# A change to a kernel

A Trainium2 kernel in raw Bass. Each change is traced through the code before it is run; then its result is given, and at the end why.

## The inputs

From the reference program:

~~~python
D_MODEL = 1024
BATCH = 1
SEQ = 512
DEPTH = 1
DEC_BATCH = 1
DEC_SEQ = 32
PAST_LEN = 128
CHUNK = 64
CONV_WIDTH = 31
D_CONV = D_MODEL
D_GMLP = D_MODEL
GMLP_CHUNK = 128
GMLP_GROUPS = 8
GMLP_GROUP_DIM = D_GMLP // GMLP_GROUPS
N_GROUPS = 4
EXPERTS_PER_GROUP = 8
N_EXPERTS = N_GROUPS * EXPERTS_PER_GROUP
TOP_K = 2
D_EXPERT = D_MODEL // 4
D_IN = 2 * D_CONV + 2 * D_GMLP + 2 * D_MODEL
EPS = 1e-6
kernel_name = "hybrid_conv_gmlp_hmoe_stream_step"
_drawn_inputs = setup_inputs
def setup_inputs(seed: int = 0) -> dict:
    key = jax.random.key(seed)
    ks = jax.random.split(key, 40)
    f32 = jnp.float32
    nrm = lambda k, shape, s: jax.random.normal(k, shape, f32) * s
    L = DEPTH
    return {
        "x_prompt": nrm(ks[0], (BATCH, SEQ, D_MODEL), 1.0),
        "x_sample": nrm(ks[1], (DEC_BATCH, DEC_SEQ, D_MODEL), 1.0),
        "cache_conv": nrm(ks[2], (L, DEC_BATCH, CONV_WIDTH - 1, D_CONV), 1.0),
        "c_prompt": nrm(ks[3], (BATCH, D_MODEL), 1.0),
        "c_sample": nrm(ks[4], (DEC_BATCH, D_MODEL), 1.0),
        "w_ada": nrm(ks[5], (L, D_MODEL, 6 * D_MODEL), 0.5 * D_MODEL ** -0.5),
        "b_ada": nrm(ks[6], (L, 6 * D_MODEL), 0.02),
        "g_norm1": 1.0 + nrm(ks[7], (L, D_MODEL), 0.02),
        "g_norm2": 1.0 + nrm(ks[8], (L, D_MODEL), 0.02),
        "w_in": nrm(ks[9], (L, D_MODEL, D_IN), D_MODEL ** -0.5),
        "b_in": nrm(ks[10], (L, D_IN), 0.02),
        "conv_w": nrm(ks[11], (L, CONV_WIDTH, D_CONV), CONV_WIDTH ** -0.5),
        "conv_b": nrm(ks[12], (L, D_CONV), 0.02),
        "ln_g": 1.0 + nrm(ks[13], (L, D_CONV), 0.02),
        "ln_b": nrm(ks[14], (L, D_CONV), 0.02),
        "w_a": nrm(ks[15], (L, D_CONV, D_MODEL), D_CONV ** -0.5),
        "v_ln_g": 1.0 + nrm(ks[16], (L, D_GMLP), 0.02),
        "v_ln_b": nrm(ks[17], (L, D_GMLP), 0.02),
        "w_s": nrm(ks[18], (L, GMLP_GROUPS, GMLP_CHUNK, GMLP_CHUNK), GMLP_CHUNK ** -0.5),
        "b_s": 1.0 + nrm(ks[19], (L, GMLP_GROUPS, GMLP_CHUNK), 0.1),
        "w_b": nrm(ks[20], (L, D_GMLP, D_MODEL), D_GMLP ** -0.5),
        "w_o": nrm(ks[21], (L, D_MODEL, D_MODEL), D_MODEL ** -0.5),
        "w_rg": nrm(ks[22], (L, D_MODEL, N_GROUPS), D_MODEL ** -0.5),
        "b_rg": nrm(ks[23], (L, N_GROUPS), 0.01),
        "w_re": nrm(ks[24], (L, D_MODEL, N_EXPERTS), D_MODEL ** -0.5),
        "b_re": nrm(ks[25], (L, N_EXPERTS), 0.01),
        "w_gate": nrm(ks[26], (L, N_EXPERTS, D_MODEL, D_EXPERT), D_MODEL ** -0.5),
        "w_up": nrm(ks[27], (L, N_EXPERTS, D_MODEL, D_EXPERT), D_MODEL ** -0.5),
        "w_down": nrm(ks[28], (L, N_EXPERTS, D_EXPERT, D_MODEL), D_EXPERT ** -0.5),
        "g_final": 1.0 + nrm(ks[29], (D_MODEL,), 0.02),
        "w_ada_f": nrm(ks[30], (D_MODEL, 2 * D_MODEL), 0.5 * D_MODEL ** -0.5),
        "b_ada_f": nrm(ks[31], (2 * D_MODEL,), 0.02),
    }
def setup_inputs(seed=0):
    import zlib
    import numpy as np
    out = dict(_drawn_inputs(seed))
    spreads = {}
    factors = {'g_norm2': 5.136,
     'b_in': 2.748,
     'conv_b': 8.0,
     'ln_g': 8.0,
     'ln_b': 8.0,
     'v_ln_g': 2.842,
     'v_ln_b': 2.873,
     'b_s': 4.05,
     'b_rg': 8.0,
     'b_re': 8.0,
     'g_final': 8.306,
     'b_ada_f': 2.812}
    for name, (base, spread) in spreads.items():
        noise = np.random.default_rng([zlib.crc32(name.encode()), seed]).standard_normal(out[name].shape)
        drawn = base * np.exp(spread * noise) if base else spread * noise
        out[name] = __import__('jax').numpy.asarray(drawn.astype(out[name].dtype))
    for name, factor in factors.items():
        out[name] = (out[name] * factor).astype(out[name].dtype)
    return out
~~~

## The kernel

This version passes the check below. Parts that the changes do not touch are left out, as marked.

~~~python
from contextlib import ExitStack
import numpy as np
import concourse.bass as bass
from concourse import mybir
F32 = mybir.dt.float32
F32R = mybir.dt.float32r
I32 = mybir.dt.int32
BF16 = mybir.dt.bfloat16
U32 = mybir.dt.uint32
ALU = mybir.AluOpType
ACT = mybir.ActivationFunctionType
AX = mybir.AxisListType.X
ds = bass.ds
P = 128
D = 1024
KT = D // P
NPROMPT, NSAMPLE = 512, 32
T = NPROMPT + NSAMPLE
TT = 5
WIDTH = [P, P, P, P, NSAMPLE]
H = T // 2
TAPS = 31
HIST = TAPS - 1
FULL = T + 2 * HIST
CONV = FULL - HIST
CH = CONV // 2
SAMPLE0 = NPROMPT + HIST
EPS = 1e-6
NG, EPG, NE = 4, 8, 32
DE = 256
SLOTS = 128
CAP = SLOTS // 2
OVER = 18
UNITS = NE + OVER
OWN = NE // 2
TILES = UNITS // 2
ALWAYS = OWN + 3
STEPS = T // CAP
NLOG = NG + NE
BLK = 512
NMOD = 8 * D
O_X, O_H, O_A, O_C, O_S, O_U, O_V, O_W = 0, 5120, 9472, 14304, 18896, 23248, 27600, 32720
# ... lines 43 to 46 left out
def build(nc, a, y_out, hist_p_out, hist_s_out, v_out):
    with ExitStack() as ctx:
        def sb(name, shape, dt=F32):
            return ctx.enter_context(nc.sbuf_tensor(name, shape, dt))
        def sem(name):
            return ctx.enter_context(nc.semaphore(name))
        PS = ctx.enter_context(nc.psum_tensor("PS", [P, 8, 512], F32))
        def split_parts(name, at, *dims):
            n = 1
            for d in dims:
                n *= d
            with ExitStack() as place:
                if at:
                    place.enter_context(nc.sbuf_tensor(f"{name}_before", [P, at], F32))
                r = place.enter_context(nc.sbuf_tensor(name, [P, n], F32R))[:, :]
            if len(dims) == 2:
                return r.rearrange("p (a b) -> p a b", b=dims[1])
            return r.rearrange("p (a b c) -> p a b c", b=dims[1], c=dims[2])
# ... lines 65 to 70 stand in the diff
            for d in dims:
                n *= d
            v = arena[:, at:at + n]
            if len(dims) == 2:
                v = v.rearrange("p (a b) -> p a b", b=dims[1])
            if len(dims) == 3:
                v = v.rearrange("p (a b c) -> p a b c", b=dims[1], c=dims[2])
            return v
        x = view(O_X, TT, D)
        hT = view(O_H, KT, T)
        aF = view(O_A, KT, FULL)
        cv = view(O_C, KT, CONV)
        aT = view(O_C, KT, CONV)
        uT = view(O_U, KT, T)
        v = view(O_V, TT, D)
        mT = view(O_V, KT, T)
        sq = view(O_V, KT, CONV)
        W = [view(O_W + 4096 * s, KT, BLK) for s in range(2)]
        WP = [view(O_W + 4096 * s, 4, KT, P) for s in range(2)]
        gB, gA = view(O_H, KT, T), view(O_A, KT, T)
        before = view(O_U + 2560, P)
# ... lines 92 to 95 left out
        W1 = [view(at, KT, BLK) for at in (O_V, O_C, O_W, O_W + 4096)]
        mod1 = view(O_S, 4 * BLK)
# ... lines 98 to 116 left out
            n = 1
            for d in dims:
                n *= d
            r = view(at_w[0], *dims)
            at_w[0] += n
            return r
        ident = sb("ident", [P, P])
        meanm = sb("meanm", [P, P])
        beforeB = sb("beforeB", [P, P], BF16)
# ... lines 126 to 132 stand in the diff
        bvb, vgb, vbb = (vecs[:, 1024 * n:1024 * (n + 1)] for n in (1, 2, 3))
        h2T = vecs[:, :].rearrange("p (k t) -> p k t", t=T)
        AW = [vecs[:, 0:KT * BLK].rearrange("p (k n) -> p k n", n=BLK), view(O_S, KT, BLK)]
        afb = [vecs[:, D * s:D * (s + 1)] for s in range(2)]
        shfb = [vecs[:, D * (2 + s):D * (3 + s)] for s in range(2)]
        wsT = sb("wsT", [P, KT, P])
        tmp = sb("tmp", [P, 4, CONV])
        tmp2 = tmp[:, :, :].rearrange("p (a b) t -> p a (b t)", b=2)
        mg, sqj = tmp2[:, 0, 0:D], tmp2[:, 1, 0:D]
        histR = tmp2[:, 1, 0:D]
        rstdc = sb("rstdc", [P, CONV])
        parts = [rstdc[:, 0:BLK], view(O_V + KT * T, BLK)]
        VT = sb("VT", [P, 360])
        S1 = sb("S1", [P, 2, KT])
        c16 = sb("c16", [16, P])
        brow = sb("brow", [2, 2, BLK])
        mrow = sb("mrow", [2, 2, BLK])
        ss = sb("ss", [P, 8])
        sd = sb("sd", [P, 8])
        rs = sb("rs", [P, 8])
        vsd = sb("vsd", [P, 8])
        bn = sb("bn", [P, 2, 6])
        mv = sb("mv", [P, TT, 2])
        wr = sb("wr", [P, KT, NLOG])
        brb = sb("brb", [P, NLOG])
        tokI = sb("tokI", [SLOTS, TILES], U32)
        pairI = sb("pairI", [SLOTS, TILES], U32)
        wslot = sb("wslot", [SLOTS, TILES])
        over_expert = sb("over_expert", [1, OVER + 1], I32)
        gidx = [sb(f"gidx{b}", [SLOTS, 1], U32) for b in range(2)]
        sidx = [sb(f"sidx{b}", [SLOTS, 1], U32) for b in range(2)]
        COL_CB, COL_BIN, COL_LG, COL_LB, COL_G1, COL_MOD = 248, 256, 304, 312, 320, 328
        mod = nc.dram_tensor("mod", (2, NMOD), F32, kind="Internal").ap()
        h2d = nc.dram_tensor("h2d", (T, D), F32, kind="Internal").ap()
        pairs = nc.dram_tensor("pairs", (2 * T, D), F32, kind="Internal").ap()
        consts = sem("consts")
        c_in, x_in, vec_in, bc_in, rt_in = (sem(n) for n in ("c_in", "x_in", "vec_in", "bc_in", "rt_in"))
        ws_in, cache_in, ws_masked = sem("ws_in"), sem("cache_in"), sem("ws_masked")
        c_silu, x_sq, x_sd = sem("c_silu"), sem("x_sq"), sem("x_sd")
# ... lines 172 to 177 stand in the diff
        mod_in = [sem("mod_in0"), sem("mod_in1")]
        bias_in = [sem("bias_in0"), sem("bias_in1")]
        mod_ps, mod_copied, mod_picked = sem("mod_ps"), sem("mod_copied"), sem("mod_picked")
        mod_added = sem("mod_added")
        mod_stored = [sem("mod_stored0"), sem("mod_stored1")]
        loads_begun, turns_begun, gathers_begun, scatters_begun = (sem(n) for n in ("loads_begun", "turns_begun", "gathers_begun", "scatters_begun"))
        ada1_in = [sem(f"ada1_in{n}") for n in range(4)]
        ada1_bias_in, ada1_ready, mod1_ps = (sem(n) for n in ("ada1_bias_in", "ada1_ready", "mod1_ps"))
        xt_ps, xt_copied, s1_ready = (sem(n) for n in ("xt_ps", "xt_copied", "s1_ready"))
        h_even, h_odd = sem("h_even"), sem("h_odd")
        ws_ps, ws_copied = sem("ws_ps"), sem("ws_copied")
        g_high, g_split = sem("g_high"), sem("g_split")
        gw_high, gw_split = sem("gw_high"), sem("gw_split")
        dve_step = sem("dve_step")
        act_step = sem("act_step")
        aF_written = sem("aF_written")
        conv_step = sem("conv_step")
# ... lines 195 to 198 left out
        centred, squared, c_std, c_normed, a_ready = (sem(n) for n in ("centred", "squared", "c_std", "c_normed", "a_ready"))
# ... lines 200 to 217 left out
        OHs = sb("OHs", [P, TT, NE], BF16)
        iotaI = sb("iotaI", [P, SLOTS], I32)
        iota = sb("iota", [P, SLOTS])
        tokidI = sb("tokidI", [P, TT], I32)
        tokid = sb("tokid", [P, TT])
        valid = sb("valid", [P, TT])
        steps = sb("steps", [P, STEPS])
# ... lines 225 to 234 left out
        OH = table(2, TT, NE)
        rank = table(2, TT)
        cmp = table(NE, STEPS)
# ... lines 238 to 241 left out
        q8 = table(2 * TT, STEPS)
        rev = table(1, EPG)
        q = table(2, TT)
        tile = table(2, TT)
        off = table(2, TT)
        TOH = table(2 * TT, UNITS)
        FOH = table(2 * TT, CAP)
        R = table(2 * TT, 2 * 3 * TILES)
        un = table(TILES)
# ... lines 251 to 257 stand in the diff
        def col(i, c):
            return slice(c, c + 1) if i is None else ds(i + c, 1)
        def slot(t):
            return (t + 1) % 2
        def tiles(eng, first, last, step, peeled=0):
            peeled += (last + 1 - first - peeled) % 2
            for t in range(first, first + peeled):
                step(None, t, slot(t))
            first += peeled
            if first <= last:
# ... lines 268 to 279 left out
        NB = 12
        V_ORDER = [(0, 0), (1, 0), None, (2, 0), (3, 0), (0, 1), (1, 1), (2, 1), (3, 1)]
        V_BANK = [0, 1, 2, 4, 5, 0, 1, 2, 3]
        w_ada = a["w_ada"][0].rearrange("(k p) n -> p k n", p=P)
        w_adaf = a["w_ada_f"].rearrange("(k p) n -> p k n", p=P)
# ... lines 285 to 291 left out
        b_adaf = a["b_ada_f"].rearrange("(o n) -> o n", o=1)
        @block.sync
        def _(sp):
            for n in range(4):
                sp.dma_start(W1[n], w_ada[:, :, n * BLK:(n + 1) * BLK]).then_inc(ada1_in[n], 16)
                if n == 0:
                    for t in range(4):
                        sp.dma_start(x[:, t, :], a["x_prompt"][0, t * P:(t + 1) * P, :]).then_inc(x_in, 16)
                    sp.dma_start(x[0:NSAMPLE, 4, :], a["x_sample"][0]).then_inc(x_in, 16)
                    sp.dma_start(mod1[0:2, :], a["b_ada"][:, 0:4 * BLK].to_broadcast([2, 4 * BLK])).then_inc(ada1_bias_in, 16)
            def half_load(n, src, col0):
                sp.wait_ge(w_used, n - 1)
                for m in range(2):
                    sp.dma_start(W[n % 2][:, 4 * m:4 * m + 4, :], src[:, 4 * m:4 * m + 4, col0:col0 + BLK]).then_inc(w_full[n % 2], 16)
# ... lines 306 to 311 left out
            for n in range(2):
                half_load(U_V + n, w_in, 3 * D + n * BLK)
            for n in range(4):
                unit_load(U_U + n, [2 * D + (2 * n + m) * P for m in range(2)])
            for n in range(8):
                c0 = 5 * D if n < 4 else 4 * D
                unit_load(U_G + n, [c0 + (2 * (n % 4) + m) * P for m in range(2)])
            for n, (src, c0) in enumerate(((w_b, 0), (w_b, BLK))):
                half_load(U_YB + n, src, c0)
            for t in range(4):
                sp.dma_start(x[:, t, :], a["x_prompt"][0, t * P:(t + 1) * P, :]).then_inc(x2_in, 16)
            sp.dma_start(x[0:NSAMPLE, 4, :], a["x_sample"][0]).then_inc(x2_in, 16)
            for n, (src, c0) in enumerate(((w_a, 0), (w_a, BLK), (w_o, 0), (w_o, BLK))):
                half_load(U_YA + n, src, c0)
# ... lines 326 to 329 left out
            for s, rows in ((0, P), (1, NSAMPLE)):
                g_rows = P if s == 0 else 2 * NSAMPLE
                sp.dma_start(g1b[s][0:g_rows, :], mod_vec(2, g_rows, s)).then_inc(mb_in, 16)
                sp.dma_start(a2b[s][0:rows, :], mod_vec(4, rows, s)).then_inc(mb_in, 16)
            sp.wait_ge(mod_added, NB)
            sp.dma_start(gn2b, a["g_norm2"].to_broadcast([P, D])).then_inc(mb2_in, 16)
            sp.wait_ge(dve_drained, KT + NGATE)
            for s, rows in ((0, P), (1, NSAMPLE)):
# ... lines 338 to 352 left out
            def owner(i, t, h):
                at = 2 * (t - 1 - OWN) + h
                at = slice(at, at + 1) if i is None else ds(i * 2 + at, 1)
                e = sp.value_load(over_expert[0:1, at], min_val=0, max_val=NE - 1)
# ... lines 357 to 374 left out
            for s, rows in ((0, P), (1, NSAMPLE)):
# ... lines 376 to 380 left out
            for t in range(TT):
                for k in range(2):
                    sp.dma_start(pair_rows[k][0:WIDTH[t], t, :], pairs[k * T + t * P:k * T + t * P + WIDTH[t], :]).then_inc(pair_in[t], 16)
# ... lines 384 to 390 left out
        def _(pe):
            def product(bank, tile_w, act, first=False):
                for k in range(KT):
                    if first:
                        pe.wait_ge(h_odd if k % 2 else h_even, 2 * (k // 2 + 1))
                    for h in range(2):
                        last = pe.matmul(PS[:, bank + h, 0:H], tile_w[:, k, :], act[:, k, h * H:(h + 1) * H],
                                         start=(k == 0), stop=(k == KT - 1))
                return last
            pe.wait_ge(consts, NCONST)
# ... lines 401 to 409 left out
            def turn_x(t):
                w = WIDTH[t]
                bank = 6 if t % 2 == 0 else 2
# ... lines 413 to 415 left out
                for j in range(KT):
                    last = pe.transpose(PS[:, bank + j // 4, (j % 4) * P:(j % 4) * P + w],
# ... lines 418 to 443 left out
            for n in range(2 * KT):
                last = pe.transpose(PS[:, 3, 2 * n:2 * n + 2], mod1[0:2, n * P:(n + 1) * P], ident[0:2, 0:2])
            last.then_inc(mod1_ps, 1)
            pe.wait_ge(ws_copied, 1)
            def product_split(bank, w_high, w_low, act_high, act_low):
                for k in range(KT):
                    for n, (w, part) in enumerate(((w_high, act_high), (w_high, act_low), (w_low, act_high))):
                        for h in range(2):
                            last = pe.matmul(PS[:, bank + h, 0:H], w[:, k, :], part[:, k, h * H:(h + 1) * H],
# ... lines 453 to 455 left out
                b = n % 2
                full(pe, U_A + n)
                pe.wait_ge(act_drained, Q_A + n - 1)
                for m in range(2):
                    last = product(4 * b + 2 * m, WP[b][:, m], hT, first=(n == 0))
                last.then_inc(w_used, 1)
            def histories(first):
                for j in range(KT):
                    last = pe.transpose(PS[0:HIST, 6 + j // 4, (j % 4) * P:(j % 4 + 1) * P], aF[:, j, first:first + HIST], ident[:, :])
# ... lines 465 to 476 stand in the diff
                            last = pe.matmul(PS[NSAMPLE * hf:NSAMPLE * (hf + 1), bank + hf, :], hT[:, k, NPROMPT:T], W[hf][:, k, :],
                                             start=False, stop=(k == KT - 1))
                else:
# ... lines 480 to 486 stand in the diff
            pe.wait_ge(v_gelu, 10)
            for n in range(4):
                b = n % 2
                full(pe, U_U + n)
                pe.wait_ge(act_drained, Q_U + n - 1)
                for m in range(2):
                    last = product(4 * b + 2 * m, WP[b][:, m], hT)
                last.then_inc(w_used, 1)
            def gate(j):
# ... lines 496 to 498 left out
                    pe.wait_ge(gate_drained, j - 1)
                last = product_split(2 * m, wH2[q % 2][:, m], wL2[q % 2][:, m], gH, gL)
                last.then_inc(gate_ps if m == 0 else w_used, 1)
            def mix(h):
                b = h % 2
                if h >= 2:
                    pe.wait_ge(dve_drained, h - 1)
                for t in range(4):
                    pe.matmul(PS[:, 4 + 2 * b, t * P:(t + 1) * P], v[:, t, h * P:(h + 1) * P], wsT[:, h, :], start=True, stop=True)
# ... lines 508 to 517 stand in the diff
            pe.wait_ge(act_drained, Q_U + 4)
            pe.wait_ge(aF_written, 4 + 2 * KT)
            histories(NPROMPT)
# ... lines 521 to 529 stand in the diff
                if h == 0:
                    pe.wait_ge(v_norm, TT)
                mix(h)
                if h == 0:
                    pe.wait_ge(centred, KT)
                mix(h + 1)
# ... lines 536 to 544 stand in the diff
                b = m % 2
                pe.wait_ge(mod_in[b], 16 * (m // 2 + 1))
                if m >= 2:
                    pe.wait_ge(mod_copied, m - 1)
                for k in range(KT):
                    q = k % 4
                    last = pe.matmul(PS[NSAMPLE * q:NSAMPLE * (q + 1), 4 + b, :], cT32[:, k, :], AW[b][:, k, :], start=(k < 4), stop=(k >= 4))
                last.then_inc(mod_ps, 1)
            def pick_mod(m):
                b = m % 2
# ... lines 555 to 562 left out
            for j in range(NGATE):
# ... lines 564 to 572 left out
                if 3 <= j < 3 + NB:
                    ada(j - 3)
                if 4 <= j < 4 + NB:
# ... lines 576 to 578 left out
            pe.wait_ge(mod_added, NB)
            def project(t, hf):
                if t < 4:
                    for k in range(KT):
                        last = pe.matmul(PS[:, (2 * t + hf) % 8, :], mT[:, k, t * P:(t + 1) * P], W[hf][:, k, :],
                                         start=(k == 0), stop=(k == KT - 1))
                    last.then_inc(o_ps, 1)
            def project_sample():
                pe.wait_ge(o_drained, 2)
                for k in range(KT):
                    for hf in range(2):
                        last = pe.matmul(PS[NSAMPLE * hf:NSAMPLE * (hf + 1), hf, :], mT[:, k, NPROMPT:T], W[hf][:, k, :],
                                         start=(k == 0), stop=(k == KT - 1))
                last.then_inc(w_used, 2)
            def turn_h2(t):
                bank = H2_BANK[t]
# ... lines 595 to 597 left out
                for j in range(KT):
                    last = pe.transpose(PS[:, bank + j // 4, (j % 4) * P:(j % 4) * P + WIDTH[t]],
# ... lines 600 to 629 left out
            for t in range(TT):
                for s in range(t + 1):
                    pe.matmul(PS[:, 1, t * NE:(t + 1) * NE], beforeB[:, :] if s == t else onesB[:, :], OHs[:, s, :],
                              start=(s == 0), stop=(s == t))
            for s in range(TT):
                last = pe.matmul(PS[:, 1, TT * NE:(TT + 1) * NE], onesB[:, :], OHs[:, s, :], start=(s == 0), stop=(s == TT - 1))
# ... lines 636 to 667 left out
            def down(i, t, b):
                pe.wait_ge(wd_full[b], cnt(i, t, 16, 16 * (1 - b)))
                pe.wait_ge(het_ready, cnt(i, t))
                for hf in range(2):
                    for k in range(2):
                        for h in range(2):
                            last = pe.matmul(PS[h * CAP:(h + 1) * CAP, 4 + 2 * b + hf, :], heT[:, k, h * CAP:(h + 1) * CAP],
                                             WD[b][h][:, k, hf * 512:(hf + 1) * 512], start=(k == 0), stop=(k == 1))
# ... lines 676 to 696 left out
        def _(act):
# ... lines 698 to 703 left out
            act.dma_start(VR[0:TAPS * KT - P, 1, :], taps[P:TAPS * KT, :]).then_inc(vec_in, 16)
            def rows(name):
                return a[name].rearrange("o (j p) -> (o j) p", p=P)
            act.dma_start(VR[TAPS * KT - P:P, 1, :], rows("conv_b")).then_inc(vec_in, 16)
# ... lines 708 to 714 left out
            act.wait_ge(consts, NCONST)
# ... lines 716 to 720 left out
            act.activation(sd[:, 0:TT], ss[:, 0:TT], ACT.Sqrt, bias=eps[:, :], scale=1.0 / D).then_inc(x_sd, 1)
            act.dma_start(vecs[:, 0:D], a["b_s"].rearrange("o h t -> o (h t)").to_broadcast([P, D])).then_inc(bc_in, 16)
            act.dma_start(bvb, a["b_in"][:, 3 * D:4 * D].to_broadcast([P, D])).then_inc(bc_in, 16)
            act.dma_start(vgb, a["v_ln_g"].to_broadcast([P, D])).then_inc(bc_in, 16)
            act.dma_start(vbb, a["v_ln_b"].to_broadcast([P, D])).then_inc(bc_in, 16)
# ... lines 726 to 733 left out
            for j in range(1, KT, 2):
                for s, (c0, c1) in enumerate(((0, NPROMPT), (NPROMPT, T))):
                    act.activation(hT[:, j, c0:c1], hT[:, j, c0:c1], ACT.Identity, scale=S1[:, s, j:j + 1],
                                   bias=VT[:, COL_MOD + 2 * j + s:COL_MOD + 2 * j + s + 1]).then_inc(h_odd, 1)
            def two(ap):
                return ap.rearrange("p (h t) -> p h t", h=2)
            act.wait_ge(start_dr, 3)
            act.wait_ge(aF_written, 4)
            for n in range(KT):
                b = 4 * (n % 2)
                act.wait_ge(w_used, U_A + n + 1)
                for bank, c0, w, at in ((b, 0, H, HIST), (b + 1, 0, NPROMPT - H, HIST + H), (b + 1, NPROMPT - H, NSAMPLE, 2 * HIST + NPROMPT)):
                    act.activation(aF[:, n, at:at + w], PS[:, bank, c0:c0 + w], ACT.Identity, bias=VT[:, COL_BIN + n:COL_BIN + n + 1]).then_inc(glu_ready, 1)
                act.activation(two(cv[:, n, 0:T]), PS[:, b + 2:b + 4, 0:H], ACT.Sigmoid,
# ... lines 748 to 753 stand in the diff
                act.wait_ge(hist_ps, n + 1)
                if n:
                    act.wait_ge(hist_stored, 16)
                act.activation(histR[0:HIST, :], PS[0:HIST, 6:8, :].rearrange("p b c -> p (b c)"), ACT.Copy).then_inc(hist_copied, 1)
                act.wait_ge(hist_copied, n + 1)
                act.dma_start(dst, histR[0:HIST, :]).then_inc(hist_stored, 16)
            for g, (what, bank) in enumerate(zip(V_ORDER, V_BANK)):
                if g in (4, 8):
                    act.wait_ge(w_used, U_V + 1 + g // 8)
                else:
                    act.wait_ge(v_ps, g + 1 if g < 4 else g)
                for hf in (0, 1) if g == 2 else (what[1],):
                    src = PS[NSAMPLE * hf:NSAMPLE * (hf + 1), bank + hf, :] if g == 2 else PS[:, bank, :]
                    t = 4 if g == 2 else what[0]
                    act.activation(v[0:WIDTH[t], t, hf * 512:(hf + 1) * 512], src, ACT.Gelu_apprx_tanh).then_inc(v_gelu, 1)
# ... lines 769 to 772 left out
            for n in range(4):
                b = n % 2
                act.wait_ge(w_used, U_U + n + 1)
                for m in range(2):
                    j = 2 * n + m
                    last = act.activation(two(uT[:, j, :]), PS[:, 4 * b + 2 * m:4 * b + 2 * m + 2, 0:H], ACT.Gelu_apprx_tanh,
                                          bias=VT[:, COL_BIN + 2 * KT + j:COL_BIN + 2 * KT + j + 1])
# ... lines 780 to 782 left out
            def gate(j):
# ... lines 784 to 788 left out
                act.activation(two(dst[:, j % KT, :]), PS[:, 2 * (j % 2):2 * (j % 2) + 2, 0:H], ACT.Sigmoid,
                               bias=VT[:, c:c + 1]).then_inc(gate_drained, 1)
# ... lines 791 to 794 left out
            act.activation(vsd[:, 0:4], mv[:, 0:4, 1], ACT.Sqrt, bias=eps[:, :])
            act.activation(vsd[0:NSAMPLE, 4:5], mv[0:NSAMPLE, 4, 1:2], ACT.Sqrt, bias=eps[0:NSAMPLE, :]).then_inc(v_sd, 1)
# ... lines 797 to 803 left out
            act.wait_ge(conv_step, TAPS * KT)
# ... lines 805 to 810 left out
            act.activation(two(rstdc[:, :]), PS[:, 4:6, 0:CH], ACT.Sqrt, bias=eps[:, :]).then_inc(c_std, 1)
            for half in range(2):
                gate(KT + 4 + half)
                for j in range(4 * half, 4 * half + 4):
                    act.wait_ge(c_normed, j + 1)
                    for at, n, first in ((0, NPROMPT, 0), (NPROMPT, NSAMPLE, SAMPLE0)):
                        act.activation(aT[:, j, at:at + n], cv[:, j, first:first + n], ACT.Silu,
                                       bias=VT[:, COL_LB + j:COL_LB + j + 1], scale=VT[:, COL_LG + j:COL_LG + j + 1]).then_inc(a_ready, 1)
            gate(NGATE - 2)
            gate(NGATE - 1)
            for m in range(NB):
                act.wait_ge(mod_ps, m + 1)
# ... lines 823 to 831 left out
            def deviation(t, done, summed, signal, scratch):
# ... lines 833 to 836 left out
                act.activation(sd[0:w, t:t + 1], ss[0:w, t:t + 1], ACT.Sqrt, bias=eps[0:w, :], scale=1.0 / D).then_inc(signal, 1)
# ... lines 838 to 857 left out
            def load_d(i, t, b):
                for h in range(2):
                    at = 2 * (t - 1) + h
                    if at < NE:
                        e = slice(at, at + 1) if i is None else ds(i * 2 + at, 1)
                    else:
                        at -= NE
                        at = slice(at, at + 1) if i is None else ds(i * 2 + at, 1)
                        e = ds(act.value_load(over_expert[0:1, at], min_val=0, max_val=NE - 1), 1)
# ... lines 867 to 872 left out
            def expert_tiles(first, last, groups):
# ... lines 874 to 876 left out
                at = first + 1
                for end, peeled in groups:
                    tiles(act, at, end, expert_tile, peeled)
                    at = end + 1
# ... lines 881 to 892 left out
        def _(dve):
            steps_done = [0]
            def then(ins):
                steps_done[0] += 1
                ins.then_inc(dve_step, 1)
                dve.wait_ge(dve_step, steps_done[0])
            def soon(ins):
                steps_done[0] += 1
                ins.then_inc(dve_step, 1)
# ... lines 902 to 905 left out
            dve.wait_ge(consts, NCONST)
# ... lines 907 to 911 left out
            soon(dve.tensor_reduce(pick[:, :], ident[:, :].rearrange("p (q c) -> p c q", c=NSAMPLE)[:, 0:2, :], AX, ALU.add))
# ... lines 913 to 919 left out
            def copy_x(t):
                w = WIDTH[t]
                bank = 6 if t % 2 == 0 else 2
                dve.wait_ge(xt_ps, t + 1)
                dve.tensor_copy(hT[:, :, t * P:t * P + w], rows_of(PS[:, bank:bank + 2, :], w)).then_inc(xt_copied, 1)
            def add_ada1(n):
                cols = slice(n * BLK, (n + 1) * BLK)
                dve.wait_ge(w_used, n + 1)
                dve.tensor_tensor(mod1[0:2, cols], PS[0:2, ADA1_BANK[n], :], mod1[0:2, cols], ALU.add).then_inc(ada1_ready, 1)
# ... lines 929 to 950 left out
            for s in range(2):
                ins = dve.scalar_tensor_tensor(out=S1[:, s, :], in0=VT[:, COL_MOD + 2 * KT + s:COL_MOD + 4 * KT:2], scalar=1.0,
                                               in1=VT[:, COL_G1:COL_G1 + KT], op0=ALU.add, op1=ALU.mult)
                if s == 0:
                    then(ins)
            ins.then_inc(s1_ready, 1)
            dve.wait_ge(s1_ready, 1)
            dve.wait_ge(xt_copied, TT)
            for j in range(0, KT, 2):
# ... lines 960 to 965 stand in the diff
                i = half * 2
                dve.wait_ge(act_drained, i + (Q_A + 2))
                dve.wait_ge(glu_ready, i * 3 + 6)
                for b in range(2):
                    for at, w, first in ((HIST, NPROMPT, 0), (2 * HIST + NPROMPT, NSAMPLE, NPROMPT)):
                        dve.tensor_tensor(tile_of(aF, i + b, at, w), tile_of(aF, i + b, at, w), tile_of(cv, i + b, first, w),
                                          ALU.mult).then_inc(aF_written, 1)
                dve.wait_ge(aF_written, i * 2 + 8)
                for k in range(TAPS):
                    for b in range(2):
                        total, src = tile_of(cv, i + b, 0, CONV), tile_of(aF, i + b, k, CONV)
                        tap = VT[:, ds(i + (k * KT + b), 1)]
                        if k == 0:
                            dve.tensor_scalar(total, src, tap, VT[:, ds(i + (COL_CB + b), 1)], ALU.mult, ALU.add).then_inc(conv_step, 1)
# ... lines 980 to 985 stand in the diff
            dve.wait_ge(bc_in, 64)
            for t in range(TT):
                w = WIDTH[t]
                dve.wait_ge(v_gelu, 7 + t if t < 4 else 4)
                for hf in range(2):
                    then(dve.bn_stats(bn[0:w, hf, :], v[0:w, t, hf * 512:(hf + 1) * 512]))
                last = dve.bn_aggr(mv[0:w, t, :], bn[0:w, :, :].rearrange("p a b -> p (a b)"))
                if t < TT - 1:
                    then(last)
# ... lines 995 to 997 left out
            for t in (3, 4, 0, 1, 2):
                w = WIDTH[t]
                vt = v[0:w, t, :]
                ins = dve.tensor_scalar(vt, vt, mv[0:w, t, 0:1], vsd[0:w, t:t + 1], ALU.subtract, ALU.mult)
                if t >= 3:
                    ins.then_inc(v_scaled, 1)
                    continue
                then(ins)
# ... lines 1006 to 1008 left out
            for j in range(KT):
                dve.tensor_tensor(two(cv[:, j, :]), two(cv[:, j, :]), PS[:, 6:8, 0:CH], ALU.subtract).then_inc(centred, 1)
            dve.wait_ge(act_drained, Q_U + 4)
            dve.wait_ge(hist_stored, 32)
            for h in range(KT):
                b = h % 2
                dve.wait_ge(mix_ps, h + 1)
                if h >= 2:
                    dve.wait_ge(gated, h - 1)
                dve.tensor_tensor(tmp[:, b, 0:NPROMPT].rearrange("p (c t) -> p c t", t=P),
                                  PS[:, 4 + 2 * b, :].rearrange("p (c t) -> p c t", t=P),
                                  bsb[:, h:h + 1, :].to_broadcast([P, 4, P]), ALU.add).then_inc(mix_added, 1)
                dve.tensor_tensor(tmp[:, b, NPROMPT:T], PS[:, 5 + 2 * b, 0:NSAMPLE], bsb[:, h, 0:NSAMPLE], ALU.add).then_inc(dve_drained, 1)
# ... lines 1022 to 1031 stand in the diff
                b, n = j % 2, U_YB + j // 4
                m_j = two(mT[:, j % KT, :])
                if j % 4 == 3:
                    dve.wait_ge(w_used, n + 1)
                else:
                    dve.wait_ge(y_ps, 3 * (j // 4) + j % 4 + 1)
                y = PS[:, 2 * b:2 * b + 2, 0:H]
                if j < KT:
                    dve.tensor_tensor(m_j, y, two(gB[:, j, :]), ALU.mult).then_inc(dve_drained, 1)
                else:
                    if j >= KT + 2:
                        dve.wait_ge(merged, j - KT - 1)
                    dve.tensor_tensor(two(tmp[:, 2 + b, 0:T]), y, two(gA[:, j - KT, :]), ALU.mult).then_inc(dve_drained, 1)
                    dve.wait_ge(dve_drained, KT + j + 1)
                    dve.tensor_tensor(m_j, m_j, two(tmp[:, 2 + b, 0:T]), ALU.add).then_inc(merged, 1)
# ... lines 1047 to 1055 left out
            for j in range(NGATE):
                merge(j)
                if 4 <= j < 4 + NB:
# ... lines 1059 to 1062 left out
            for s, rows in ((0, P), (1, NSAMPLE)):
                then(dve.scalar_tensor_tensor(out=a2b[s][0:rows, :], in0=a2b[s][0:rows, :], scalar=1.0, in1=gn2b[0:rows, :],
                                              op0=ALU.add, op1=ALU.mult))
            for t in range(TT):
                w, s = WIDTH[t], t // 4
                for hf in range(2):
                    if t < 4:
                        dve.wait_ge(o_ps, (1, 3, 2, 4)[2 * t + hf] if t < 2 else 2 * t + hf + 1)
                    else:
                        dve.wait_ge(w_used, U_O + 2)
                    cols, r0 = slice(hf * 512, (hf + 1) * 512), NSAMPLE if (t, hf) == (4, 1) else 0
                    dve.tensor_tensor(mg[0:w, cols], PS[r0:r0 + w, (2 * t + hf) % 8, :], g1b[s][r0:r0 + w, cols], ALU.mult).then_inc(o_drained, 1)
# ... lines 1075 to 1094 left out
            for k in range(2):
                soon(dve.tensor_copy(vals[:, 0, k, :], tokid[:, :]))
                soon(dve.tensor_scalar(vals[:, 1, k, :], tokid[:, :], 1.0, float(k * T + 1), ALU.mult, ALU.add))
# ... lines 1098 to 1103 left out
            then(dve.tensor_tensor(lg[0:NSAMPLE, 4, :], PS[0:NSAMPLE, 4, 4 * NLOG:5 * NLOG], brb[0:NSAMPLE, :], ALU.add))
            groups = lg[:, :, 0:NG]
            first_one(one_g, groups, NG, mx[:, 0, :])
            soon(dve.tensor_tensor(diffs[:, :, 0:NG], groups, wide(mx[:, 0, :].unsqueeze(2), P, TT, NG), ALU.subtract))
# ... lines 1108 to 1117 left out
            dve.tensor_tensor(diffs[:, :, NG], mx[:, 2, :], mx[:, 1, :], ALU.subtract).then_inc(log_ready, 1)
            then(dve.tensor_tensor(one_g, one_g, wide(valid[:, :].unsqueeze(2), P, TT, NG), ALU.mult))
            for g in range(NG):
                for k in range(2):
                    ins = dve.tensor_tensor(OH[:, k, :, g * EPG:(g + 1) * EPG], one_e[:, k], wide(one_g[:, :, g:g + 1], P, TT, EPG), ALU.mult)
                    (then if (g, k) == (NG - 1, 1) else soon)(ins)
# ... lines 1124 to 1140 left out
            then(dve.tensor_tensor(cmp, wide(PS[:, 1, TT * NE:(TT + 1) * NE].unsqueeze(2), P, NE, STEPS),
                                   wide(steps[:, :].unsqueeze(1), P, NE, STEPS), ALU.is_gt))
            soon(dve.tensor_reduce(cum[:, 0, NE:2 * NE], cmp, AX, ALU.add))
            then(dve.tensor_reduce(flat["rank"], prod, AX, ALU.add))
            at, step = 0, 1
            while step < NE:
                then(dve.tensor_tensor(cum[:, 1 - at, NE:2 * NE], cum[:, at, NE:2 * NE], cum[:, at, NE - step:2 * NE - step], ALU.add))
                at, step = 1 - at, 2 * step
            upto, before_it = cum[:, at, NE:2 * NE], cum[:, at, NE - 1:2 * NE - 1]
            dot(flat["ovs"], before_it)
            then(dve.tensor_tensor(q8, wide(flat["rank"].unsqueeze(2), P, 2 * TT, STEPS), wide(steps[:, :].unsqueeze(1), P, 2 * TT, STEPS), ALU.is_ge))
# ... lines 1152 to 1154 left out
            soon(dve.scalar_tensor_tensor(out=flat["ovs"], in0=flat["ovs"], scalar=float(NE - 1), in1=flat["eid"], op0=ALU.add, op1=ALU.subtract))
# ... lines 1156 to 1161 left out
            for n in range(3):
                what = vals[:, n].rearrange("p k t -> p (k t)")
                for h in range(2):
                    at = (3 * h + n) * TILES
                    last = dve.tensor_tensor(R[:, :, at:at + TILES], TOH[:, :, h::2], wide(what.unsqueeze(2), P, 2 * TT, TILES), ALU.mult)
# ... lines 1167 to 1180 left out
            dve.wait_ge(dve_step, steps_done[0])
# ... lines 1182 to 1214 left out
            for s, rows in ((0, P), (1, NSAMPLE)):
# ... lines 1216 to 1235 left out
        def _(pool):
            pool.memset(cT32[:, :, :], 0.0).then_inc(consts, 1)
            pool.memset(ident[:, :], 0.0).then_inc(consts, 1)
            pool.memset(before, 1.0).then_inc(consts, 1)
            pool.memset(valid[:, :], 1.0).then_inc(consts, 1)
            pool.wait_ge(consts, 4)
            pool.affine_select(out=ident[:, :], in_=ident[:, :], compare_op=ALU.not_equal, fill=1.0, base=0,
                               pattern=[[-1, P]], channel_multiplier=1).then_inc(consts, 1)
            pool.affine_select(out=before, in_=before, compare_op=ALU.is_gt, fill=0.0, base=0,
                               pattern=[[1, P]], channel_multiplier=-1).then_inc(consts, 1)
            pool.affine_select(out=valid[:, :], in_=valid[:, :], compare_op=ALU.is_gt, fill=0.0, base=T,
                               pattern=[[-P, TT]], channel_multiplier=-1).then_inc(consts, 1)
            pool.iota(iotaI[:, :], pattern=[[1, SLOTS]], base=0, channel_multiplier=0).then_inc(consts, 1)
# ... lines 1249 to 1255 stand in the diff
            for m in range(STEPS):
                pool.memset(steps[:, m:m + 1], float(CAP * (m + 1))).then_inc(consts, 1)
            pool.memset(aF[:, :, 0:HIST], 0.0).then_inc(aF_written, 4)
            pool.wait_ge(ws_in, 16)
            for h in range(KT):
                pool.affine_select(out=wsR[:, h, :], in_=wsR[:, h, :], compare_op=ALU.is_ge, fill=0.0, base=0,
                                   pattern=[[-1, P]], channel_multiplier=1).then_inc(ws_masked, 1)
            def low_gate(q):
                for m in range(2):
                    pool.wait_ge(gw_high, 2 * q + m + 1)
                    pool.tensor_tensor(wL2[q % 2][:, m], WP[q % 2][:, m], wH2[q % 2][:, m], ALU.subtract).then_inc(gw_split, 1)
            low_gate(0)
            low_gate(1)
            pool.wait_ge(bc_in, 64)
# ... lines 1270 to 1272 left out
                pool.tensor_tensor(vt, vt, vgb[0:WIDTH[t], :], ALU.mult).then_inc(v_gained, 1)
                pool.wait_ge(v_gained, t - 2)
                pool.tensor_tensor(vt, vt, vbb[0:WIDTH[t], :], ALU.add).then_inc(v_norm, 1)
            pool.wait_ge(v_norm, TT)
            pool.dma_start(v_out, v[0:NSAMPLE, 4, :]).then_inc(v_stored, 16)
            low_gate(2)
            low_gate(3)
            pool.wait_ge(mix_ps, KT)
            pool.wait_ge(v_stored, 16)
# ... lines 1282 to 1303 stand in the diff
            last_token, last_pair = pool.to_reg(T - 1), pool.to_reg(2 * T - 1)
            def gather(i, t, b):
                if t >= 3:
                    pool.wait_ge(t_ps, cnt(i, t, 1, -2))
                pool.tensor_copy(gidx[b][:, :], tokI[:, col(i, t - 1)]).then_inc(g_idx, 1)
                pool.wait_ge(g_idx, cnt(i, t))
                pool.sem_inc(gathers_begun)
                pool.indirect_dma_start(out=G[:, b, :], out_offset=None, in_=h2d,
                                        in_offset=bass.IndirectOffsetOnAxis(ap=gidx[b][:, 0:1], axis=0),
# ... lines 1313 to 1344 left out
_INS = ["x_prompt", "x_sample", "cache_conv", "c_prompt", "c_sample", "w_ada", "b_ada", "g_norm1", "g_norm2",
        "w_in", "b_in", "conv_w", "conv_b", "ln_g", "ln_b", "w_a", "v_ln_g", "v_ln_b", "w_s", "b_s", "w_b", "w_o",
        "w_rg", "b_rg", "w_re", "b_re", "w_gate", "w_up", "w_down", "g_final", "w_ada_f", "b_ada_f"]
def kernel(**inputs):
# ... lines 1349 to 1354 left out
    outs = [nc.dram_tensor(name, shape, F32, kind="ExternalOutput").ap() for name, shape in
            (("y", (T, D)), ("hist_prompt", (HIST, D)), ("hist_sample", (HIST, D)), ("v_rows", (NSAMPLE, D)))]
# ... lines 1357 to 1359 left out
    return (y[:NPROMPT].reshape(1, NPROMPT, D), y[NPROMPT:].reshape(1, NSAMPLE, D),
            r["hist_prompt"].reshape(1, 1, HIST, D), r["hist_sample"].reshape(1, 1, HIST, D),
            r["v_rows"].reshape(1, 1, NSAMPLE, D))
~~~

## The check

Each version is built for the chip and then run in the instruction-level simulator with its race detector on. The run must end, and the outputs must be finite and agree with the reference within bounds. A version can fail by a data race, a semaphore race, a deadlock, NaN or inf, wrong values, a read of memory that it has not written, or a refusal by the build. The simulator fills memory that was never written with NaN and refuses most reads of bytes that still belong to an earlier tile.

## Change 1, to the kernel above

~~~diff
--- before.py
+++ after.py
@@ -65,6 +65,11 @@
         gH, gL = split_parts("gH", O_S, KT, T), split_parts("gL", O_X, KT, T)
         wH2 = [split_parts(f"wH2{s}", O_W + 4096 * s + 2048, 2, KT, P) for s in range(2)]
         wL2 = [split_parts(f"wL2{s}", O_W + 4096 * s, 2, KT, P) for s in range(2)]
+        def halves_of(at, n):
+            with ExitStack() as place:
+                place.enter_context(nc.sbuf_tensor("b3_before", [P, at], F32))
+                return place.enter_context(nc.sbuf_tensor("b3", [P, n], BF16))[:, :]
+        b3 = halves_of(O_X + KT * T, D)
         arena = sb("arena", [P, ARENA])
         def view(at, *dims):
             n = 1
@@ -126,7 +131,6 @@
         onesB = sb("onesB", [P, P], BF16)
         eps = sb("eps", [P, 1])
         pick = sb("pick", [P, 2])
-        ones1 = sb("ones1", [1, P])
         vecs = sb("vecs", [P, KT * T])
         cT32 = vecs[:, 4096:KT * T].rearrange("p (k c) -> p k c", c=NSAMPLE)
         bsb = vecs[:, 0:1024].rearrange("p (h t) -> p h t", t=P)
@@ -172,6 +176,7 @@
         start_ps, start_dr, xn_ready = sem("start_ps"), sem("start_dr"), sem("xn_ready")
         w_full = [sem("w_full0"), sem("w_full1")]
         x2_in = sem("x2_in")
+        bias_split, conv_sum = sem("bias_split"), sem("conv_sum")
         glu_ready, gate_ps, gate_drained, y_ps = sem("glu_ready"), sem("gate_ps"), sem("gate_drained"), sem("y_ps")
         w_used = sem("w_used")
         act_drained = sem("act_drained")
@@ -251,7 +256,7 @@
         ocmp = table(OVER, NE)
         oex = table(OVER)
         assert at_w[0] <= ARENA
-        NCONST = 15 + STEPS
+        NCONST = 14 + STEPS
         block = ctx.enter_context(nc.Block())
         def cnt(i, c, per=1, more=0):
             return c * per + more if i is None else i * per + (c * per + more)
@@ -465,12 +470,12 @@
                 last.then_inc(hist_ps, 1)
             pe.wait_ge(act_drained, Q_A + 8)
             full(pe, U_V)
-            pe.wait_ge(bc_in, 64)
+            pe.wait_ge(bias_split, 3)
             for g, (what, bank) in enumerate(zip(V_ORDER, V_BANK)):
                 if g == 2:
                     full(pe, U_V + 1)
                     for hf in range(2):
-                        pe.matmul(PS[NSAMPLE * hf:NSAMPLE * (hf + 1), bank + hf, :], ones1[0:1, 0:NSAMPLE], bvb[0:1, hf * 512:(hf + 1) * 512],
+                        pe.matmul(PS[NSAMPLE * hf:NSAMPLE * (hf + 1), bank + hf, :], onesB[:, 0:NSAMPLE], b3[:, hf * 512:(hf + 1) * 512],
                                   start=True, stop=False)
                     for k in range(KT):
                         for hf in range(2):
@@ -480,7 +485,7 @@
                     t, hf = what
                     if g >= 5:
                         pe.wait_ge(v_gelu, g - 4)
-                    pe.matmul(PS[:, bank, :], ones1[0:1, :], bvb[0:1, hf * 512:(hf + 1) * 512], start=True, stop=False)
+                    pe.matmul(PS[:, bank, :], onesB[:, :], b3[:, hf * 512:(hf + 1) * 512], start=True, stop=False)
                     for k in range(KT):
                         last = pe.matmul(PS[:, bank, :], hT[:, k, t * P:(t + 1) * P], W[hf][:, k, :], start=False, stop=(k == KT - 1))
                 last.then_inc(w_used if g in (4, 8) else v_ps, 1)
@@ -508,10 +513,8 @@
                 pe.matmul(PS[:, 5 + 2 * b, 0:NSAMPLE], v[0:NSAMPLE, 4, h * P:(h + 1) * P],
                           wsT[0:NSAMPLE, h, 0:NSAMPLE], start=True, stop=True).then_inc(mix_ps, 1)
             def over_features(bank, src):
-                for j in range(KT):
-                    for h in range(2):
-                        last = pe.matmul(PS[:, bank + h, 0:CH], meanm[:, :], src[:, j, h * CH:(h + 1) * CH],
-                                         start=(j == 0), stop=(j == KT - 1))
+                for h in range(2):
+                    last = pe.matmul(PS[:, bank + h, 0:CH], meanm[:, :], src[:, h * CH:(h + 1) * CH], start=True, stop=True)
                 last.then_inc(stat_ps, 1)
             pe.wait_ge(g_split, KT)
             gate(0)
@@ -521,9 +524,9 @@
             gate(1)
             pe.wait_ge(hist_copied, 1)
             histories(FULL - HIST)
-            pe.wait_ge(conv_step, TAPS * KT)
+            pe.wait_ge(conv_sum, 1)
             pe.wait_ge(hist_copied, 2)
-            over_features(6, cv)
+            over_features(6, rstdc)
             gate(2)
             gate(3)
             for h in range(0, KT, 2):
@@ -536,9 +539,9 @@
                 gate(4 + h // 2)
             for j in range(8, 12):
                 gate(j)
-            pe.wait_ge(squared, KT)
+            pe.wait_ge(conv_sum, 2)
             pe.wait_ge(dve_drained, KT)
-            over_features(4, sq)
+            over_features(4, rstdc)
             for j in range(12, NGATE):
                 gate(j)
             def ada(m):
@@ -748,6 +751,7 @@
                                bias=VT[:, COL_BIN + KT + n:COL_BIN + KT + n + 1]).then_inc(act_drained, 1)
             act.wait_ge(h_even, KT)
             act.wait_ge(h_odd, KT)
+            act.wait_ge(bias_split, 3)
             for j in range(KT):
                 act.activation(gH[:, j, :], hT[:, j, :], ACT.Copy).then_inc(g_high, 1)
             def store_history(n, dst):
@@ -960,6 +964,15 @@
                 for s, (c0, c1) in enumerate(((0, NPROMPT), (NPROMPT, T))):
                     dve.tensor_scalar(hT[:, j, c0:c1], hT[:, j, c0:c1], S1[:, s, j:j + 1],
                                       VT[:, COL_MOD + 2 * j + s:COL_MOD + 2 * j + s + 1], ALU.mult, ALU.add).then_inc(h_even, 1)
+            dve.wait_ge(bc_in, 64)
+            then(dve.memset(b3, 0.0))
+            rest, piece = bvb[0:1, :], mod1[0:1, 0:D]
+            for r in range(3):
+                dve.tensor_copy(b3[32 * r:32 * r + 1, :], rest).then_inc(bias_split, 1)
+                if r < 2:
+                    dve.wait_ge(bias_split, r + 1)
+                    then(dve.tensor_copy(piece, b3[32 * r:32 * r + 1, :]))
+                    then(dve.tensor_tensor(rest, rest, piece, ALU.subtract))
             def tile_of(buf, j, c0, n):
                 return buf[:, ds(j, 1), c0:c0 + n].rearrange("p o t -> p (o t)")
             with dve.Fori(0, KT // 2) as half:
@@ -980,6 +993,15 @@
                         else:
                             dve.wait_ge(conv_step, i * TAPS + (2 * (k - 1) + b + 1))
                             dve.scalar_tensor_tensor(out=total, in0=src, scalar=tap, in1=total, op0=ALU.mult, op1=ALU.add).then_inc(conv_step, 1)
+            def add_tiles(src):
+                dve.wait_ge(dve_step, steps_done[0])
+                for j in range(1, KT):
+                    ins = dve.tensor_tensor(rstdc[:, :], src[:, 0, :] if j == 1 else rstdc[:, :], src[:, j, :], ALU.add)
+                    if j < KT - 1:
+                        then(ins)
+                ins.then_inc(conv_sum, 1)
+            dve.wait_ge(conv_step, TAPS * KT)
+            add_tiles(cv)
             dve.wait_ge(g_high, KT)
             for j in range(KT):
                 dve.tensor_tensor(gL[:, j, :], hT[:, j, :], gH[:, j, :], ALU.subtract).then_inc(g_split, 1)
@@ -1022,10 +1044,11 @@
                 dve.wait_ge(mix_added, h + 1)
                 dve.wait_ge(dve_drained, h + 1)
                 dve.tensor_tensor(uT[:, h, :], uT[:, h, :], tmp[:, b, 0:T], ALU.mult).then_inc(gated, 1)
+            dve.wait_ge(squared, KT)
+            add_tiles(sq)
             dve.wait_ge(centred, KT)
             dve.wait_ge(c_std, 1)
             then(dve.reciprocal(rstdc[:, :], rstdc[:, :]))
-            dve.wait_ge(squared, KT)
             for j in range(KT):
                 dve.tensor_tensor(cv[:, j, :], cv[:, j, :], rstdc[:, :], ALU.mult).then_inc(c_normed, 1)
             def merge(j):
@@ -1249,7 +1272,6 @@
             pool.iota(tokidI[:, :], pattern=[[P, TT]], base=0, channel_multiplier=1).then_inc(consts, 1)
             pool.memset(meanm[:, :], 1.0 / D).then_inc(consts, 1)
             pool.memset(onesB[:, :], 1.0).then_inc(consts, 1)
-            pool.memset(ones1[:, :], 1.0).then_inc(consts, 1)
             pool.memset(eps[:, :], EPS).then_inc(consts, 1)
             pool.memset(ss[:, :], 1.0).then_inc(consts, 1)
             pool.memset(vsd[:, :], 1.0).then_inc(consts, 1)
@@ -1282,22 +1304,31 @@
             for j in range(KT):
                 pool.wait_ge(centred, j + 1)
                 pool.tensor_tensor(sq[:, j, :], cv[:, j, :], cv[:, j, :], ALU.mult).then_inc(squared, 1)
+            def mod_of(m):
+                return (w_ada, a["b_ada"], (4 + m) * BLK) if m < 8 else (w_adaf, b_adaf, (m - 8) * BLK)
             def load_mod(m):
-                src, bias, c0 = (w_ada, a["b_ada"], (4 + m) * BLK) if m < 8 else (w_adaf, b_adaf, (m - 8) * BLK)
+                src, bias, c0 = mod_of(m)
                 pool.dma_start(AW[m % 2], src[:, :, c0:c0 + BLK]).then_inc(mod_in[m % 2], 16)
+            def load_bias(m):
+                src, bias, c0 = mod_of(m)
                 pool.dma_start(brow[:, m % 2, :], bias[:, c0:c0 + BLK].to_broadcast([2, BLK])).then_inc(bias_in[m % 2], 16)
             for q in range(4, 8):
                 low_gate(q)
                 if q == 4:
                     pool.wait_ge(gated, KT)
                     load_mod(0)
+                    load_bias(0)
+                    load_bias(1)
             pool.wait_ge(w_used, U_YB)
             load_mod(1)
             for m in range(NB):
+                if m + 2 < NB:
+                    pool.wait_ge(mod_ps, m + 1)
+                    load_mod(m + 2)
                 pool.wait_ge(mod_added, m + 1)
                 pool.dma_start(mod[:, (4 + m) * BLK:(5 + m) * BLK], mrow[:, m % 2, :]).then_inc(mod_stored[m % 2], 16)
                 if m + 2 < NB:
-                    load_mod(m + 2)
+                    load_bias(m + 2)
             pool.wait_ge(routed, 1)
             pool.wait_ge(h2_stored[0], 48)
             pool.wait_ge(h2_stored[1], 32)
~~~

### Trace

**Step 1. Inventory.**
- `b3`: bf16 [P, 1024] placed under the arena at `O_X + KT*T`. It adds a name but no room.
- `ones1` and its memset go; `NCONST` goes from 15 to 14 + STEPS.
- New semaphores `bias_split` and `conv_sum`.
- PE v units: the bias matmul is now `onesB` x `b3`, after `bias_split` 3.
- `over_features`: one matmul per half from `rstdc`, banks 6-7 then 4-5, after `conv_sum` 1 and 2.
- ACT: waits for `bias_split` 3 before writing `gH`.
- DVE: the three-way bias split (`b3`, `bvb` row 0, `mod1` row 0), `add_tiles(cv)`, `add_tiles(sq)`, and a moved `squared` wait.
- Pool: `load_mod` is split; `load_bias` goes to `brow`; a new `mod_ps` wait appears.

**Step 2. Constants.** Printed increments are 4 memsets, 3 affine selects, `iotaI`, `tokidI`, `meanm`, `onesB`, `eps`, `ss` and `vsd`. That is 4+3+2+5 = 14, plus STEPS. `NCONST` agrees, and PE's first wait covers `onesB`. Whether an unseen line still names `ones1` is not shown.

**Step 3. Where does `b3` lie?** KT*T = 4352, so it starts at word 4352 and spans 1024*2/4 = 512 words, to 4864. `gL` is words 0 to 4352, adjacent but disjoint. `x` is words 0 to 5120, so `b3` covers `x[:, 4, 256:768]`. The placement mirrors `split_parts`, taken before `arena` is allocated and released on return, so the base is the same. Is x tile 4 dead by then? DVE has passed `dve.wait_ge(xt_copied, TT)`, and `copy_x` followed `xt_ps`, so PE's transposes have finished. The sum-of-squares reads precede `x_sd` and the transposed data. The next writer is SP's x reload, after `half_load(U_YB + 1)` waits for `w_used >= U_YB`, which is beyond every v unit.

**Step 4. Split arithmetic and hazards.** `dve.wait_ge(bc_in, 64)` means that all four broadcasts have landed, so `bvb` is written. The memset is followed by its own wait.
- r=0: row 0 = bf16(rest), wait 1, piece = row 0, wait, rest -= piece, wait.
- r=1: row 32 likewise, wait 2.
- r=2: row 64 takes the remainder; count 3.

Every same-engine read of a fresh result has a semaphore wait, one of the cures that the Trainium skill's Vector engine page names. Starts at partitions 0, 32 and 64 are quadrant starts; the copies have one input, and the subtraction has both inputs at partition 0, so the two-quadrant hang does not apply. Three 8-bit significands carry the 24 bits of fp32. The other 125 rows of `b3` are zero, so `onesB.T @ b3` gives the bias on every row, not a multiple of it.

**Step 5. `piece` in `mod1`.** `mod1[0:1, 0:1024]` is at O_S, also the start of `gH`. Its last earlier readers are PE's transposes under `mod1_ps`; `S1` is built from `VT[:, COL_MOD...]`, which comes from them, and DVE waits for `s1_ready` before this point. The copy into VT is left out, but that dependency must exist for S1. ACT's `gH` writes could otherwise collide, and `act.wait_ge(bias_split, 3)` orders them: the third copy is issued only after the last subtraction completed.

**Step 6. PE v groups.** g=0: bank 0, `start=True` with bf16 operands, then eight fp32 matmuls. g=2: outputs start at partitions 0 and 32 in banks 2 and 3, one 32-column tile each. Output is fp32 PSUM, and the contraction is 128 rows on both sides. Could waiting for `bias_split` stall PE for ever? DVE's split comes before the `Fori` that needs `act_drained`, and needs only `bc_in`, `xt_copied` and `s1_ready`, none of which depends on the v units. No cycle.

**Step 7. First sum.** After `conv_step` 248, j=1 writes `rstdc` = cv0+cv1, waits, j=2..6 do the same, and j=7 increments `conv_sum` to 1. Only one increment per call. PE waits 1 and `hist_copied` 2, then writes banks 6 and 7 with CH = 287 columns; 2*287 = 574 = CONV. `meanm` is 1/1024, and the partition sum of the tile sum gives the mean. Does centring overwrite `cv` too early? DVE reads PS 6:8 through `stat_ps`, whose wait is in left-out lines; that result exists only after `conv_sum`.

**Step 8. Second sum.** The j=1 add overwrites `rstdc`. PE's first read finished before `stat_ps` 1, which centring needed, so the write is later. All `sq` tiles are written, by `dve.wait_ge(squared, KT)`. This also orders Pool's reads of `cv` before the normalising multiply, which is why removing the later wait loses nothing. PE reads after `conv_sum` 2; ACT's Sqrt overwrites `rstdc` after reading banks 4-5, hence after PE. Reciprocal follows `c_std`.

**Step 9. Deadlock around `squared`?** Pool squares after `mix_ps` 8 and `centred` 8. PE's mixes need v, `centred` and `dve_drained`, and gates 4-7 need low gates 2 and 3, which Pool does earlier. DVE completes `gated` 8 before waiting for `squared`. Gates 8-11 need `low_gate(4)` and `(5)`, after the squares; Pool's `gated` 8 is already issued by DVE. PE then meets `conv_sum` 2, which needs neither PE's later work nor ACT's. The chain advances.

**Step 10. Reuse after `sq` and `rstdc`.** `parts` uses `rstdc[:, 0:512]` and O_V+4352, inside sq tile 7. The final add finished before `conv_sum` 2, so before `c_std` and all `c_normed`, which ACT awaits before its Silu. `mT` writes by DVE also follow `c_std`.

**Step 11. Pool's mod loads.** Bias 0 and 1 use separate `brow` halves and semaphores. `load_mod(1)` still follows `w_used >= U_YB`, so `gH` is dead. Trip m=0: `mod_ps` 1 means PE has read `AW[0]`; load 2 raises `mod_in[0]` to 32, awaited by ada(2) as 16*(2//2+1) = 32. Trip m=5: `mod_ps` 6, load 7 into `AW[1]`, target 64. Trip m=9 loads 11, target 96; m=10 and 11 load nothing. One load per semaphore is in flight. `load_bias(m+2)` stays after `mod_added` m+1, the release of `brow`.

**Step 12. Can Pool and PE block?** ada(3) at j=6 needs load 3, issued in trip 1 after `mod_added` 1 and `mod_ps` 2. Those come from the pick of 0 in the j=4 turn and ada(1) at j=4, both earlier in PE order. In general ada(m) needs ada(m-2) and the pick of m-3, both earlier in PE order. At the end, `mod_added` 12 is reached by the last picks.

**Step 13. Weighing.** No fault is found. The riskiest access is the reuse of `rstdc` between PE's first mean and DVE's second sum, closed by centring's dependence on `stat_ps`; next is `piece` under `gH`, closed by `act.wait_ge(bias_split, 3)`. Residual risk lies in left-out waits and left-out users of x's tail. The forecast is a pass.

Verdict before the run: it passes the check (chance of passing: 83 in 100).

### Result

The version passed the check. It also gave the right result on a Trainium2 chip.

## Why change 1 passed

A near version failed with a data race:

~~~text
RaceCondition: Single-core race (core 0)
WRITE(gH) without proper synchronization with prior op READ(arena) which is DVE instruction #40, but this WRITE is only synchronized with DVE instructions through #33.
Prior Instruction I-4104 : DVE TensorTensor wait:S[dve_step]>=11 out=[dt.float32@vecs_set+1024:[[4352, 1], [1, 1024]]] in=[dt.float32@vecs_set+1024:[[4352, 1], [1, 1024]], dt.float32@arena_set+18896:[[40912, 1], [1, 1024]]] op=AluOpType.subtract  update:S[dve_step]++1
[cut]
~~~

From that version to this one:

~~~diff
--- before.py
+++ after.py
@@ -752,4 +752,5 @@
             act.wait_ge(h_even, KT)
             act.wait_ge(h_odd, KT)
+            act.wait_ge(bias_split, 3)
             for j in range(KT):
                 act.activation(gH[:, j, :], hT[:, j, :], ACT.Copy).then_inc(g_high, 1)
~~~

The tightest place is row 0 of `mod1`. `mod1` is `view(O_S, 4 * BLK)` and `gH` is `split_parts("gH", O_S, KT, T)`, so both start at word 18896. The new split borrows `mod1[0:1, 0:D]` as `piece`. DVE writes it and reads it in the subtraction, while ACT writes `gH` over the same bytes.

The near version's message names this pair: the gH write against DVE instruction #40. That is a TensorTensor subtract reading `arena_set+18896` for 1024 words, with ACT synchronised with DVE only through #33. ACT's printed waits there were `h_even` and `h_odd`. `h_even` covers the normalisation that DVE issues before the split, and `h_odd` counts ACT's own.

The two versions differ by `act.wait_ge(bias_split, 3)`. The third increment comes from the r=2 copy, and DVE reaches that copy only after `then(...)` has waited for the last subtraction. One wait therefore orders every use of `piece` before the first `gH` write. The code sets this rule: before another engine writes bytes lent under another name, it needs a wait that covers their last user, and the message confirms it for this pair.

The changed version also gave the right result on a chip. The near version on a chip: not run.

The trace in hindsight. The forecast was right. Step 5 decided it: it found `piece` under `gH` and closed it with the `bias_split` wait, the pair the near version's message names; step 13 ranked it second.

Step 9 holds: Pool's own wait is `centred, j + 1`, but it comes after `mix_ps` 8, and PE waits for `centred` 8 before its second mix. Step 10 is wrong where it says "O_V+4352, inside sq tile 7"; that tile spans words 4018 to 4592, and the part runs 4352 to 4864, 272 words past it.

Steps 2, 3, 5, 7 and 11 lean on left-out lines. The pass shows that no remaining `ones1` use, x-tail conflict or missing `stat_ps` order broke the check.

To carry over. When a change borrows dead bytes as scratch, find every other name placed at that offset and check that the next writer on another engine waits for the last scratch read, not merely for an earlier result of the same engine.
